# A change to a kernel

A Trainium2 kernel in raw Bass. Each change is traced through the code before it is run; then its result is given, and at the end why.

## The inputs

From the reference program:

~~~python
D_MODEL = 1024
BATCH = 1
SEQ = 256
DEPTH = 2
DEC_BATCH = 8
DEC_SEQ = 8
PAST_LEN = 2048
PAGE_SIZE = 128
GLA_HEADS = 4
GLA_DK = D_MODEL // 16
GLA_DV = D_MODEL // 8
GLA_LOWRANK = 16
GLA_TAU = 16.0
RET_HEADS = 4
RET_DK = D_MODEL // 16
RET_DV = D_MODEL // 8
ROPE_BASE = 10000.0
MIX_CHUNK = 32
XA_HEADS = 4
XA_DH = D_MODEL // 8
MEM_LEN = 256
D_FF = ((8 * D_MODEL // 3 + 255) // 256) * 256
CONV_W = 3
NORM_EPS = 1e-6
N_BRANCH = 3
SPLIT_SIZES = (GLA_HEADS * GLA_DK, GLA_HEADS * GLA_DK, GLA_HEADS * GLA_DV, GLA_HEADS * GLA_DV, GLA_LOWRANK,
               RET_HEADS * RET_DK, RET_HEADS * RET_DK, RET_HEADS * RET_DV, RET_HEADS * RET_DV,
               XA_HEADS * XA_DH, N_BRANCH * D_MODEL)
IN_COLS = sum(SPLIT_SIZES)
kernel_name = 'gla_retnet_memxattn_convffn_step'
~~~

The reference program's inputs, by name, type and shape:

~~~text
x_prompt: float32 [1, 256, 1024]
x_sample: float32 [8, 8, 1024]
mem_prompt: float32 [1, 256, 1024]
state_gla: float32 [2, 8, 4, 64, 128]
state_ret: float32 [2, 8, 4, 64, 128]
state_ffn_conv: float32 [2, 8, 2, 2816]
cache_mem_k: float32 [2, 8, 256, 4, 128]
cache_mem_v: float32 [2, 8, 256, 4, 128]
norm1_g: float32 [2, 1024]
w_in: float32 [2, 1024, 6672]
gla_a_up: float32 [2, 16, 256]
gla_a_b: float32 [2, 256]
gla_onorm_g: float32 [2, 512]
ret_gnorm_g: float32 [2, 512]
mem_norm_g: float32 [2, 1024]
w_mem_kv: float32 [2, 1024, 1024]
w_br_gla: float32 [2, 512, 1024]
w_br_ret: float32 [2, 512, 1024]
w_br_xa: float32 [2, 512, 1024]
b_gate: float32 [2, 3072]
w_out: float32 [2, 1024, 1024]
norm2_g: float32 [2, 1024]
w_up: float32 [2, 1024, 5632]
conv_w: float32 [2, 3, 2816]
conv_b: float32 [2, 2816]
w_down: float32 [2, 2816, 1024]
final_g: float32 [1024]
~~~

## The kernel

This version passes the check below. Parts that the changes do not touch are left out, as marked.

~~~python
import math
from contextlib import ExitStack
import concourse.bass as bass
import numpy as np
from concourse import mybir
D_MODEL, SEQ, DEPTH, DEC_BATCH, DEC_SEQ, PAST = 1024, 256, 2, 8, 8, 2048
HEADS, DK, DV, LOWRANK, CHUNK, MEM = 4, 64, 128, 16, 32, 256
D_FF, CONV_W, ROPE_BASE = 2816, 3, 10000.0
P = 128
KT_ = D_MODEL // P
NS = DEC_BATCH * DEC_SEQ
T = SEQ + NS
# ... lines 13 to 16 left out
UW = 8 * P
XSCALE = float(DV) ** -0.5
U_PAR, U_MK, U_MV, U_GA, U_XQ, U_QK, U_GV, U_RV, U_SIL, U_GATE = 0, 1, 5, 9, 10, 14, 22, 26, 30, 38
U_BR, U_OUT, U_UP1, U_DN1, U_UP2, U_DN2, UNITS = 62, 74, 82, 106, 118, 138, 148
C_N1, C_N2, C_MN, C_BG, C_CW, C_CB, C_AB, C_ON, C_GN, C_AU = 0, 8, 16, 24, 48, 114, 136, 138, 142, 146
C_CS = C_AU + 256
NPAR = C_CS + FT * 16
K_ID, K_ONE, K_CEN, K_PERM, K_MASK, K_COS, K_SIN = 0, 128, 256, 384, 512, 832, 1152
K_DQ, K_DK, K_RST, K_DE, K_BM, K_CM, NCON = 1472, 2112, 2752, 3072, 3076, 3084, 3088
def build_trunk(nc, w, x_in, mem_in, cache_k, cache_v, st_in, consts, final_g,
# ... lines 27 to 31 left out
    with ctx:
        def sb(name, shape, dt=f32):
            return ctx.enter_context(nc.sbuf_tensor(name, shape, dt))
        def sem(name):
            return ctx.enter_context(nc.semaphore(name))
        raw = sb("raw", [P, 4, UW])
        whi = sb("whi", [P, 4, UW], f32r)
        wlo = sb("wlo", [P, 2, UW], f32r)
        x = sb("x", [P, KT_, T])
        hh = sb("hh", [P, KT_, T], f32r)
        hl = sb("hl", [P, KT_, T], f32r)
        oh = sb("oh", [P, 12, T], f32r)
        ol = sb("ol", [P, 12, T], f32r)
        par = sb("par", [P, NPAR])
# ... lines 46 to 48 left out
        rmem_t = sb("rmem_t", [P, 16])
# ... lines 50 to 61 left out
        def at(o, *dims):
            n = math.prod(dims)
            v = arena[:, o:o + n]
            if len(dims) == 2:
                v = v.rearrange("p (a b) -> p a b", a=dims[0])
            if len(dims) == 3:
                v = v.rearrange("p (a b c) -> p a b c", a=dims[0], b=dims[1])
            return v
        o_qk = ar(8 * T)
# ... lines 71 to 73 left out
        memraw = at(o_v, KT_, MEM)
# ... lines 75 to 85 left out
        s0 = at(o_s + 1024, 2, 8, P)
# ... lines 87 to 92 left out
        pT = at(o_g + 8448, 2, 2, MEM)
        sS = at(o_g + 9472, 512)
        zsb, tmpa, ln1 = at(o_sil, 2, T), at(o_sil + 2 * T, 2, T), at(o_sil + 4 * T, 2, T)
        bcum, eb = at(o_sil + 6 * T, 2, T), at(o_gn, 2, T)
        enb, ee = at(o_sil + 2 * T, 2, T), at(o_sil + 4 * T, 2, T)
        rt = at(o_gn + 2 * T, 2, T)
        osb, gsq, gri, of_ = at(o_gn, 2 * T), at(o_gn + 2 * T, 2 * T), at(o_ke, 2 * T), at(o_ke + 2 * T, 2 * T)
        PART = (slice(0, 2 * SEQ), slice(2 * SEQ, 2 * T))
# ... lines 101 to 106 stand in the diff
        AP_ = 258 + 80
        apad = [at(o_g + i * 340, 340) for i in range(2)]
        cc = [[at(o_g + 700 + (3 * i + k) * 340, 340) for k in range(3)] for i in range(2)]
        gg = [at(o_g + 2800 + i * 340, 340) for i in range(2)]
        ff, tb = at(o_g + 3500, 2, T), at(o_g + 3500 + 2 * T, 2, T)
        ident, ones, cent, perm = (con[:, k:k + P] for k in (K_ID, K_ONE, K_CEN, K_PERM))
        pb = [ctx.enter_context(nc.psum_tensor(f"bank{i}", [P, 512], f32)) for i in range(8)]
        A, C, B = pb[0:2], pb[2:4], pb[4:8]
        RB = [A[0], A[1], B[3]]
        loaded = [sem(f"unit_loaded{i}") for i in range(4)]
        hi_ready, lo_ready, unit_done = sem("hi_ready"), sem("lo_ready"), sem("unit_done")
        x_in_s, con_s, mem_s, fg_s = sem("x_loaded"), sem("consts_loaded"), sem("mem_loaded"), sem("final_g_loaded")
        cache_s = [sem(f"cache_loaded{i}") for i in range(4)]
        st_s = [sem(f"state_loaded{i}") for i in range(2)]
# ... lines 121 to 127 stand in the diff
        xscore, xmax, xexp, xp_ready = sem("xscores_done"), sem("xmax_ready"), sem("xexp_ready"), sem("xprobs_ready")
        xpt, xpt_ready, xo_done, xoh, xol = sem("xprobs_turned"), sem("xprobsT_ready"), sem("xout_done"), sem("xout_hi"), sem("xout_lo")
        xk_used, xv_used, xst = sem("cache_k_used"), sem("cache_v_used"), sem("sample_scoresT_ready")
        z_done, ln_ready, b_ready, eb_ready = sem("z_done"), sem("ln_ready"), sem("cumsum_ready"), sem("decays_ready")
        rot_done, rot_used, ke_ready, qd_ready = sem("rot_done"), sem("rot_used"), sem("kend_ready"), sem("qdkd_ready")
        v_ready, kt_done, kt_ready, ktm_ready, ktc_ready = (sem(n) for n in ("v_ready", "kendT_done", "kendT_ready", "kendT_of_batches", "kendT_of_chunks"))
        up_done, sc_done, scm_ready, s_ready = sem("chunk_updates_done"), sem("scores_done"), sem("scores_masked"), sem("states_ready")
        o_done, us_done, snew = sem("o_done"), sem("sample_updates_done"), sem("sample_states_new")
        osb_ready, xc_done, gsq_ready, gss_done, gsr_ready = sem("o_copied"), sem("o_centred"), sem("o_squared"), sem("o_square_summed"), sem("o_rms_ready")
        of_ready, ohr, olr = sem("o_final"), sem("o_hi_ready"), sem("o_lo_ready")
        sig_ready, sil_ready = sem("sigmoid_ready"), sem("silu_ready")
        br_used, mg_ready, mgh, mgl = sem("branch_products_used"), sem("merged_ready"), sem("merged_hi"), sem("merged_lo")
        x_ready = sem("x_updated")
        ap_ready = sem("a_scaled")
# ... lines 142 to 147 stand in the diff
        ACT_PER, DVE_PER = PER["act"], PER["dve"]
        act_n, dve_n = [0], [0]
        block = ctx.enter_context(nc.Block())
        @block.sync
        def _(sp):
            sp.dma_start(con[:, 0:K_MASK], consts[:, 0:K_MASK]).then_inc(mat_s, 16)
            for j in range(2):
                sp.dma_start(memraw[:, 4 * j:4 * j + 4, :], mem_in[:, 4 * j:4 * j + 4, :]).then_inc(mem0_s[j], 16)
# ... lines 156 to 163 left out
            with sp.Fori(1, DEPTH * UNITS // 4) as i:
                for s in range(4):
                    src = w[sp.snap(i * 4 + s)]
                    sp.wait_ge(hi_ready, i * 4 + s - 3)
                    sp.wait_ge(lo_ready, i * 4 + s - 3)
                    sp.dma_start(raw[:, s, :], src).then_inc(loaded[s], 16)
        @block.gpsimd
        def _(pool):
            def lo(u, s, l, iv=0):
                pool.wait_ge(hi_ready, l * UNITS + iv + u + 1)
                pool.wait_ge(unit_done, l * UNITS + iv + u - 1)
                pool.tensor_tensor(out=wlo[:, s % 2, :], in0=raw[:, s, :], in1=whi[:, s, :].bitcast(f32),
                                   op=ALU.subtract).then_inc(lo_ready, 1)
# ... lines 177 to 182 stand in the diff
                lo(2, 2, l)
                lo(3, 3, l)
                with pool.Fori(1, UNITS // 4) as i:
                    for s in range(4):
                        lo(s, s, l, i * 4)
        @block.scalar
        def _(act):
            l = [0]
            def link(ins):
                act_n[0] += 1
                ins.then_inc(act_c, 1)
                return ins
            def wait_chain():
                act.wait_ge(act_c, l[0] * ACT_PER + act_n[0])
            def hi(u, iv=0):
                s = u % 4
                act.wait_ge(loaded[s], (l[0] * UNITS + iv + (u - s)) * 4 + 16)
                if not (isinstance(iv, int) and iv + u < 4):
                    act.wait_ge(unit_done, l[0] * UNITS + iv + u - 3)
                nc.scalar.activation(whi[:, s, :], raw[:, s, :], ACT.Copy).then_inc(hi_ready, 1)
            def done(u, iv=0):
                act.wait_ge(unit_done, l[0] * UNITS + iv + u + 1)
            def squares(j, base):
                act.wait_ge(sq_used, l[0] * 16 + base + j - 1)
                nc.scalar.activation(sq[:, j % 2, :], x[:, j, :], ACT.Square).then_inc(sq_ready, 1)
# ... lines 208 to 211 left out
            for j in range(KT_):
# ... lines 213 to 215 left out
                nc.scalar.activation(sq[:, j % 2, 0:MEM], memraw[:, j, :], ACT.Square).then_inc(sq_ready, 1)
            act.wait_ge(sq_used, 8)
            nc.scalar.activation(rs[:, 0:MEM], B[0][:, 0:MEM], ACT.Sqrt, bias=zp[:, 0:1], scale=1.0 / D_MODEL).then_inc(rs_ready, 1)
            act.wait_ge(x_in_s, 32)
            for j in range(4):
                act.wait_ge(sq_used, 8 + j - 1)
# ... lines 222 to 229 stand in the diff
                nc.scalar.activation(par[:, :], raw[:, 0, 0:NPAR], ACT.Copy).then_inc(hi_ready, 1)
# ... lines 231 to 240 stand in the diff
                hi(3)
                for m in (6, 7):
                    act.wait_ge(x_ready, lv * 24 + 16 + m + 1)
                    squares(m, 8)
                hi(4)
                done(U_MK)
                hi(U_MK + 4)
                rms(C[1], lv * 16 + 16)
# ... lines 249 to 252 left out
                act.dma_start(mk_out[lv], memK).then_inc(out_s["mk"], 16)
                act.wait_ge(rmt_ready, 1)
                for u in range(U_MV, U_GA):
                    done(u)
                    if u == U_GA - 1:
                        for mtile in range(2):
                            nc.scalar.activation(memV[:, mtile, :], B[mtile][:, :], ACT.Copy, scale=rmem_t[:, 8 * mtile:8 * mtile + 1]).then_inc(memv_ready, 1)
                    hi(u + 4)
                    for j in (2 * (u - U_MV), 2 * (u - U_MV) + 1):
                        act.wait_ge(hf_ready, lv * 8 + j + 1)
                        nc.scalar.activation(oh[:, j, :], hf[:, j, :], ACT.Copy).then_inc(hh_ready, 1)
                act.wait_ge(memv_ready, lv * 2 + 2)
                act.dma_start(mv_out[lv], memV).then_inc(out_s["mv"], 16)
                done(U_GA)
                nc.scalar.activation(tmpa[0:LOWRANK, 0, :], A[U_GA % 2][0:LOWRANK, 0:T], ACT.Copy).then_inc(evac, 1)
                hi(U_GA + 4)
                for h in range(4):
                    u = U_XQ + h
                    done(u)
                    nc.scalar.activation(xq[:, h, :], A[u % 2][:, 0:T], ACT.Copy).then_inc(evac, 1)
# ... lines 273 to 361 left out
                for u in (U_GV + 2, U_GV + 3):
                    done(u)
                    if u == U_RV - 1:
                        for a in range(3):
                            nc.scalar.activation(vt[:, 0, a, :], B[a][:, :], ACT.Copy).then_inc(v_ready, 1)
# ... lines 367 to 369 left out
                for u in range(U_RV, U_SIL):
                    done(u)
                    if u == U_SIL - 1:
                        for a in range(3):
                            nc.scalar.activation(vt[:, 1, a, :], RB[a][:, :], ACT.Copy).then_inc(v_ready, 1)
                    hi(u + 4)
                    for p in ((0, 1, 2), (3,), (), ())[u - U_RV]:
                        act.wait_ge(kt_done, lv * 4 + p + 1)
                        nc.scalar.activation(kT[:, p].rearrange("p a b -> p (a b)"), B[p % 3][:, 0:3 * P], ACT.Copy).then_inc(kt_ready, 1)
# ... lines 379 to 382 left out
                act.wait_ge(out_s["mk"], lv * 16 + 16)
                act.wait_ge(out_s["mv"], lv * 16 + 16)
                act.wait_ge(xol, lv * 5 + 5)
                for p in range(2):
                    act.dma_start(s0[:, p], st_in[lv, p]).then_inc(st_s[p], 16)
                def gated(u):
                    done(u)
                    if u < U_GATE:
                        i = u - U_SIL
                        nc.scalar.activation(sil[:, i, :], A[u % 2][:, 0:T], ACT.Sigmoid).then_inc(sig_ready, 1)
                    else:
                        j = u - U_GATE
                        nc.scalar.activation(G[:, j, :], A[u % 2][:, 0:T], ACT.Sigmoid,
                                             bias=par[:, C_BG + j:C_BG + j + 1]).then_inc(evac, 1)
                    hi(u + 4)
                for p in range(4):
                    u = U_SIL + 8 * p
                    gated(u)
                    gated(u + 1)
# ... lines 402 to 431 stand in the diff
                        act.dma_start(s0[:, p], st_in[lv, p + 2]).then_inc(st_s[p], 16)
                for mp in range(4):
                    for b in range(3):
                        hi_u = U_BR + 3 * mp + b
                        done(hi_u)
                        hi(hi_u + 4)
                    for mm in range(2):
                        m = 2 * mp + mm
                        act.wait_ge(mg_ready, lv * 8 + m + 1)
                        nc.scalar.activation(oh[:, m, :], mf[:, m, :], ACT.Copy).then_inc(mgh, 1)
                for m in range(KT_):
# ... lines 443 to 446 left out
                    nc.scalar.activation(hh[:, m, :], x[:, m, :], ACT.Copy, scale=par[:, C_N2 + m:C_N2 + m + 1]).then_inc(hh_ready, 1)
                    squares(m, 16)
                rms(B[3], lv * 16 + 24)
                def ups(u0, n, j0):
                    with act.Fori(0, n // 2) as i:
                        for s in range(2):
# ... lines 453 to 456 left out
                            nc.scalar.activation(sv[:, :, 0:2], par[:, bass.ds(k * 16 + C_CS, 16)].rearrange("p (b t) -> p b t", b=8),
                                                 ACT.Copy).then_inc(a_ready, 1)
# ... lines 459 to 466 left out
                            hi(u + 5, i * 4)
                            act.wait_ge(f_ready, lv * FT + i * 2 + (j0 + s + 1) + 8)
                            nc.scalar.activation(oh[:, i * 2 + s, :], ff[:, s, :], ACT.Copy).then_inc(fh_ready, 1)
                ups(U_UP1, FA, 0)
                for u in range(U_DN1, U_UP2):
                    done(u)
                    hi(u + 4)
                ups(U_UP2, FB, FA)
# ... lines 475 to 485 stand in the diff
                act.wait_ge(out_s["conv"], lv * 16 + 16)
                act.wait_ge(mem_s, lv * 16 + 16)
                act.wait_ge(out_s["sst0"], lv * 32 + 32)
                act.wait_ge(out_s["sst1"], lv * 32 + 32)
                assert act_n[0] == ACT_PER
            l[0] = DEPTH
            for m in range(4, KT_):
# ... lines 493 to 501 stand in the diff
            V = nc.vector
            def link(ins):
                dve_n[0] += 1
                ins.then_inc(dve_c, 1)
                dve.wait_ge(dve_c, l[0] * DVE_PER + dve_n[0])
            V.memset(zp[:, 0:1], EPS).then_inc(prol, 1)
            V.memset(zp[:, 1:2], GEPS).then_inc(prol, 1)
# ... lines 509 to 514 stand in the diff
            dve.wait_ge(x_in_s, 32)
            dve.sem_inc(x_ready, 24)
            for e in range(2):
                V.memset(qz[64 - 64 * e:128 - 64 * e, e, :], 0.0).then_inc(qz_zero, 1)
            dve.sem_inc(f_ready, 8)
            def inverse_rms(rv):
                dve.wait_ge(rs_ready, rv)
                link(V.reciprocal(rs[:, :], rs[:, :]))
            def norm(gain, hv, xh, xl):
                for j in range(KT_ + 1):
                    if j < KT_:
                        V.scalar_tensor_tensor(out=hf[:, j, :], in0=x[:, j, :], scalar=gain[:, j:j + 1], in1=rs[:, :],
                                               op0=ALU.mult, op1=ALU.mult).then_inc(hf_ready, 1)
                    if j and xh is not None:
                        dve.wait_ge(hh_ready, hv + j)
                        V.tensor_tensor(out=xl[:, j - 1, :], in0=hf[:, j - 1, :], in1=xh[:, j - 1, :].bitcast(f32),
                                        op=ALU.subtract).then_inc(hl_ready, 1)
# ... lines 532 to 541 stand in the diff
                    dve.wait_ge(unit_done, lv * UNITS + U_MK + h + 1)
                    V.tensor_tensor(out=memK[:, h, :], in0=A[(U_MK + h) % 2][:, 0:MEM], in1=rmem[:, :], op=ALU.mult).then_inc(memk_ready, 1)
                norm(par[:, C_N1:C_N1 + 8], lv * 16, oh, ol)
                def xmaxes(e):
                    dve.wait_ge(xscore, lv * 5 + e + 1)
                    bank = B[e] if e < 4 else C[1]
                    link(V.tensor_reduce(out=sml[:, 4 * e:4 * e + 2], in_=bank[:, :].rearrange("p (a m) -> p a m", a=2),
                                         axis=AX.X, op=ALU.max))
                    V.tensor_scalar(sml[:, 4 * e + 2:4 * e + 4], sml[:, 4 * e:4 * e + 2], -XSCALE, None, ALU.mult).then_inc(xmax, 1)
# ... lines 551 to 559 left out
                def xlo(e):
# ... lines 561 to 565 left out
                    V.tensor_tensor(out=o, in0=i0, in1=i1.bitcast(f32), op=ALU.subtract).then_inc(xol, 1)
# ... lines 567 to 625 left out
                def silu(i):
                    dve.wait_ge(sig_ready, lv * 8 + i + 1)
                    V.scalar_tensor_tensor(out=sil[:, i, :], in0=sil[:, i, :], scalar=par[:, C_ON + i:C_ON + i + 1],
                                           in1=A[(U_SIL + i) % 2][:, 0:T], op0=ALU.mult, op1=ALU.mult).then_inc(sil_ready, 1)
                def pair_operands(p):
# ... lines 631 to 634 left out
                    for a in range(2):
                        V.tensor_tensor(out=kTc[:, 4 * a:4 * a + 4, :], in0=kT[:, p, a:a + 1, :].to_broadcast([P, 4, P]),
                                        in1=con[:, K_CM:K_CM + 4].rearrange("p (b o) -> p b o", o=1).to_broadcast([P, 4, P]),
                                        op=ALU.mult).then_inc(ktc_ready, 1)
                    V.tensor_tensor(out=kTm[64:128, :, :], in0=kT[64:128, p, 2:3, :].to_broadcast([64, 8, P]),
                                    in1=con[64:128, K_BM:K_BM + 8].rearrange("p (b o) -> p b o", o=1).to_broadcast([64, 8, P]),
                                    op=ALU.mult).then_inc(ktm_ready, 1)
# ... lines 642 to 645 left out
                for p in range(4):
# ... lines 647 to 649 left out
                    if p:
                        dve.wait_ge(out_s["pst"], lv * 64 + p * 16)
# ... lines 652 to 666 left out
                    dve.sem_inc(carrier, 1)
                    for e in range(2):
                        V.copy_predicated(scm[:, e * SEQ:(e + 1) * SEQ], mask[:, 0:SEQ], C[0][:, e * SEQ:(e + 1) * SEQ]).then_inc(scm_ready, 1)
                        V.copy_predicated(scm[:, 2 * SEQ + e * NS:2 * SEQ + (e + 1) * NS], mask[:, SEQ:T],
                                          C[1][:, e * NS:(e + 1) * NS]).then_inc(scm_ready, 1)
                    if p == 0:
# ... lines 673 to 691 stand in the diff
                        dve.wait_ge(gsr_ready, lv * 8 + 2 * p + j + 1)
                        link(V.reciprocal(gri[:, PART[j]], gri[:, PART[j]]))
                        if p == 0 and j == 0:
                            silu(6)
                        link(V.tensor_tensor(out=of_[:, PART[j]], in0=C[j][:, 0:2 * (SEQ, NS)[j]], in1=gri[:, PART[j]], op=ALU.mult))
                        V.tensor_tensor(out=heads(of_[:, PART[j]]), in0=heads(of_[:, PART[j]]), in1=sil[:, 2 * p:2 * p + 2, TOK[j]],
                                        op=ALU.mult).then_inc(of_ready, 1)
                    if p == 0:
                        silu(7)
                    for j in range(2):
                        dve.wait_ge(ohr, lv * 8 + 2 * p + j + 1)
                        V.tensor_tensor(out=hl[:, 2 * p:2 * p + 2, TOK[j]], in0=heads(of_[:, PART[j]]), in1=hh[:, 2 * p:2 * p + 2, TOK[j]].bitcast(f32),
                                        op=ALU.subtract).then_inc(olr, 1)
                dve.wait_ge(evac, lv * EVACS + 37)
                BR = [A, C, B]
                for mp in range(4):
                    for b in range(3):
                        dve.wait_ge(unit_done, lv * UNITS + U_BR + 3 * mp + b + 1)
                        for mm in range(2):
                            m = 2 * mp + mm
                            V.tensor_tensor(out=(acc if b == 0 else mt)[:, mm, :], in0=BR[b][mm][:, 0:T], in1=G[:, 8 * b + m, :],
                                            op=ALU.mult).then_inc(br_used, 1)
                        dve.wait_ge(br_used, lv * 24 + 6 * mp + 2 * b + 2)
# ... lines 715 to 717 left out
                        if b == 2:
# ... lines 719 to 721 left out
                            for mm in range(2):
                                m = 2 * mp + mm
                                dve.wait_ge(mgh, lv * 8 + m + 1)
                                V.tensor_tensor(out=ol[:, m, :], in0=mf[:, m, :], in1=oh[:, m, :].bitcast(f32),
                                                op=ALU.subtract).then_inc(mgl, 1)
                for m in range(KT_):
                    dve.wait_ge(unit_done, lv * UNITS + U_OUT + m + 1)
                    V.tensor_tensor(out=x[:, m, :], in0=x[:, m, :], in1=A[m % 2][:, 0:T], op=ALU.add).then_inc(x_ready, 1)
                    dve.wait_ge(x_ready, lv * 24 + 24 + m + 1)
                    dve.wait_ge(hh_ready, lv * 16 + 8 + m + 1)
                    V.scalar_tensor_tensor(out=hl[:, m, :], in0=x[:, m, :], scalar=par[:, C_N2 + m:C_N2 + m + 1],
                                           in1=hh[:, m, :].bitcast(f32), op0=ALU.mult, op1=ALU.subtract).then_inc(hl_ready, 1)
# ... lines 734 to 736 left out
                def ups(j0, n, banks, u0):
                    base = dve_n[0]
                    dve.sem_inc(carrier, 1)
                    with dve.Fori(0, n // 2) as i:
# ... lines 741 to 743 left out
                        for s in range(2):
# ... lines 745 to 767 left out
                            V.tensor_tensor(out=ol[:, i * 2 + s, :], in0=ff[:, s, :], in1=oh[:, i * 2 + s, :].bitcast(f32),
                                            op=ALU.subtract).then_inc(fl_ready, 1)
                            dve.wait_ge(fl_ready, lv * FT + i * 2 + (j0 + s + 1))
                    dve_n[0] = base + 10 * (n // 2)
                def downs(u_q0, u_q1, banks):
                    for q, u in ((0, u_q0), (1, u_q1)):
                        dve.wait_ge(unit_done, lv * UNITS + u)
# ... lines 775 to 788 left out
        def _(pe):
            l = [0]
            MM = nc.tensor.matmul
            def ready(u, iv=0):
                pe.wait_ge(hi_ready, l[0] * UNITS + iv + u + 1)
                pe.wait_ge(lo_ready, l[0] * UNITS + iv + u + 1)
            def three(out, s, c, n, xh, xl, first, last, flip=False):
                wh, wl = whi[:, s % 4, c:c + n], wlo[:, s % 2, c:c + n]
                prods = ((wh, xh), (wh, xl), (wl, xh))
                for i, (a, b) in enumerate(prods):
                    if flip:
                        a, b = b, a
                    r = MM(out, a, b, start=first and i == 0, stop=last and i == 2, skip_group_check=True)
                return r
            def wait_bank(u):
                if U_MK + 2 <= u < U_MV:
                    pe.wait_ge(memk_ready, l[0] * 4 + u - 2)
                elif u == U_GA:
                    pe.wait_ge(memk_ready, l[0] * 4 + 4)
# ... lines 808 to 814 stand in the diff
                    pe.wait_ge(evac, l[0] * EVACS + 13 + u - U_GATE - 1)
                elif U_OUT <= u < U_OUT + 2:
                    pe.wait_ge(br_used, l[0] * 24 + 24)
                elif U_OUT + 2 <= u < U_UP1:
                    pe.wait_ge(x_ready, l[0] * 24 + 24 + u - U_OUT - 1)
            def unit(u, xh, xl, n, first_wait=None, small=None):
                wait_bank(u)
                ready(u)
                for k in range(KT_):
                    if first_wait is not None:
                        pe.wait_ge(first_wait[0], first_wait[1] + k + 1)
                    wh, wl, o = whi[:, u % 4, k * P:(k + 1) * P], wlo[:, u % 2, k * P:(k + 1) * P], A[u % 2][:, 0:n]
                    for i, (a, b) in enumerate(((wh, xh), (wh, xl), (wl, xh))):
                        r = MM(o, a, b[:, k, 0:n], start=k == 0 and i == 0, stop=k == KT_ - 1 and i == 2, skip_group_check=True)
                        if small is not None and k * 3 + i < 23:
                            small(k * 3 + i)
                r.then_inc(unit_done, 1)
            def vunit(u, i, xh, xl, toks, banks, small=None):
                ready(u)
                for kk in range(2):
                    k = 2 * i + kk
                    wh, wl = whi[:, u % 4, kk * 512:(kk + 1) * 512], wlo[:, u % 2, kk * 512:(kk + 1) * 512]
                    for a, t0 in enumerate(toks):
                        for j, (x_, w_) in enumerate(((xh, wh), (xl, wh), (xh, wl))):
                            r = MM(banks[a][:, :], x_[:, k, t0:t0 + P], w_, start=k == 0 and j == 0, stop=k == KT_ - 1 and j == 2,
                                   skip_group_check=True)
                            n = kk * 3 * len(toks) + 3 * a + j
                            if small is not None and n < 17:
                                small(n)
                r.then_inc(unit_done, 1)
# ... lines 845 to 850 stand in the diff
            for j in range(4):
                sumsq(j, 8 + j + 1, C[1])
            pe.wait_ge(prol, 3)
            for a in range(2):
                r = MM(B[1][:, 8 * a:8 * a + 8], rmem[:, a * P:(a + 1) * P], ident[:, 0:8], start=True, stop=True, skip_group_check=True)
            r.then_inc(rmt_done, 1)
            with pe.Fori(0, DEPTH) as lv:
# ... lines 858 to 865 stand in the diff
                for i in range(4):
                    vunit(U_MV + i, i, hh, hl, (0, P), B)
                unit(U_GA, oh, ol, T, (hl_ready, lv * 16))
                for h in range(4):
                    unit(U_XQ + h, oh, ol, T)
                pe.wait_ge(memv_ready, lv * 2 + 2)
                pe.wait_ge(evac, lv * EVACS + 5)
                for e in range(4):
                    for a in range(2):
                        r = MM(B[e][:, a * MEM:(a + 1) * MEM], xq[:, e, a * P:(a + 1) * P], memK[:, e, :], start=True, stop=True,
                               skip_group_check=True)
# ... lines 877 to 941 left out
                pe.wait_ge(xol, lv * 5 + 3)
# ... lines 943 to 955 left out
                pe.wait_ge(evac, lv * EVACS + 13)
                pe.wait_ge(xol, lv * 5 + 4)
# ... lines 958 to 962 left out
                for i in range(4):
                    vunit(U_RV + i, i, oh, ol, toks, RB, lambda n: sample_values(2 * i, n))
                    if i == 0:
                        pe.wait_ge(v_ready, lv * 6 + 3)
                        for p in range(3):
                            turn_keys(p)
# ... lines 969 to 975 stand in the diff
                    if i >= 2 * NCH:
                        return
                    c, e = i // 2, i % 2
                    h = 2 * (p % 2) + e
                    r = MM(B[c // 4][64 * e:64 * e + 64, (c % 4) * P:(c % 4) * P + P], kTc[:, c, 64 * e:64 * e + 64],
                           vt[:, p // 2, c // 4, h * P:(h + 1) * P], start=True, stop=True, skip_group_check=True)
                    if i == 2 * NCH - 1:
                        r.then_inc(up_done, 1)
                def sample_update(p, i):
                    if i >= 2 * DEC_BATCH:
                        return
                    b, e = i // 2, i % 2
                    h = 2 * (p % 2) + e
                    r = MM(B[2 + b // 4][64 * e:64 * e + 64, (b % 4) * P:(b % 4) * P + P], kTm[64:128, b, 64 * e:64 * e + 64],
                           vt[64:128, p // 2, 2, h * P:(h + 1) * P], start=True, stop=True, skip_group_check=True, tile_position=(64, 64 * e))
                    if i == 2 * DEC_BATCH - 1:
                        r.then_inc(us_done, 1)
                def output(p, i):
                    if i < 6:
                        e, a = i % 2, i // 2
                        h = 2 * (p % 2) + e
                        if a < 2:
                            o, t0 = C[0][:, e * SEQ + a * P:e * SEQ + (a + 1) * P], e * SEQ + a * P
                            MM(o, vt[:, p // 2, a, h * P:(h + 1) * P], scm[:, t0:t0 + P], start=i == 0, stop=False, skip_group_check=True)
                        else:
                            t0 = 2 * SEQ + e * NS
                            MM(C[1][:, e * NS:(e + 1) * NS], vt[:, p // 2, 2, h * P:(h + 1) * P], scm[:, t0:t0 + NS], start=e == 0, stop=False,
                               skip_group_check=True)
                    elif i < 6 + NCH - 1:
                        c = i - 5
                        MM(heads(C[0][:, :])[:, :, c * CHUNK:(c + 1) * CHUNK], S[:, c - 1, :], qz[:, :, c * CHUNK:(c + 1) * CHUNK],
                           start=False, stop=c == NCH - 1, skip_group_check=True)
                    elif i < 6 + NCH - 1 + DEC_BATCH:
                        b = i - 6 - NCH + 1
                        r = MM(heads(C[1][:, 0:2 * NS])[:, :, 8 * b:8 * b + 8], s0[:, p % 2, b, :], qz[:, :, SEQ + 8 * b:SEQ + 8 * b + 8],
                               start=False, stop=b == 7, skip_group_check=True)
# ... lines 1012 to 1018 stand in the diff
                    pe.wait_ge(ktc_ready, lv * 8 + 2 * p + 2)
                    gated(u, lambda i: chunk_update(p, i))
# ... lines 1021 to 1056 stand in the diff
                        for mm in range(2):
                            for k in range(4):
                                xh, xl = (oh[:, 8 + k, :], ol[:, 8 + k, :]) if b == 2 else (hh[:, 4 * b + k, :], hl[:, 4 * b + k, :])
                                r = three(BR[b][mm][:, 0:T], u, (mm * 4 + k) * P, P, xh, xl, k == 0, k == 3)
                        r.then_inc(unit_done, 1)
                for m in range(KT_):
                    unit(U_OUT + m, oh, ol, T, (mgl, lv * 8) if m == 0 else None)
                    if m:
                        sumsq(m - 1, lv * 16 + 16 + m, B[3])
                def up_unit(u, i, bank, first=False):
# ... lines 1067 to 1073 left out
                    r.then_inc(unit_done, 1)
# ... lines 1075 to 1078 left out
                def ups(u0, n, j0, banks, peel):
# ... lines 1080 to 1083 left out
                    pe.sem_inc(carrier, 1)
# ... lines 1085 to 1087 left out
                def downs(u0, n, j0, banks, sums):
                    u = u0
                    for q in range(2):
                        for i in range(n // 2):
# ... lines 1092 to 1099 left out
                            r.then_inc(unit_done, 1)
                            u += 1
                            if sums and q == 1 and i < 4:
                                if i == 0:
                                    pe.wait_ge(x_ready, lv * 24 + 24 + 20)
                                sumsq(i, lv * 16 + 24 + i + 1, C[1])
                AC = [A[0], A[1], C[0], C[1]]
                ups(U_UP1, FA, 0, AC, True)
                downs(U_DN1, FA, 0, [B, AC], False)
                pe.wait_ge(x_ready, lv * 24 + 24 + 12)
# ... lines 1110 to 1119 stand in the diff
    c[:, K_ID:K_ID + P] = np.eye(P)
    c[:, K_ONE:K_ONE + P] = 1.0
    c[:, K_CEN:K_CEN + P] = np.eye(P) - 1.0 / P
    for m in range(P):
        if m % DK < DK // 2:
# ... lines 1125 to 1152 left out
def stream(i, a):
# ... lines 1154 to 1156 left out
    at = np.cumsum([0] + sizes)
    col = {n: w_in[:, at[j]:at[j + 1]] for j, n in enumerate(names)}
    par = np.zeros((P, UW), np.float32)
    by = lambda v: v.reshape(-1, P).T
# ... lines 1161 to 1182 left out
def kernel(**inputs):
# ... lines 1184 to 1207 left out
    sst = r["sst_out"].reshape(DEPTH, 2, 2, P, DEC_BATCH, DV).transpose(1, 0, 4, 2, 3, 5).reshape(2, DEPTH, DEC_BATCH, HEADS, DK, DV)
# ... lines 1209 to 1215 left out
~~~

## The check

Each version is built for the chip and then run in the instruction-level simulator with its race detector on. The run must end, and the outputs must be finite and agree with the reference within bounds. A version can fail by a data race, a semaphore race, a deadlock, NaN or inf, wrong values, a read of memory that it has not written, or a refusal by the build. The simulator fills memory that was never written with NaN and refuses most reads of bytes that still belong to an earlier tile.

## Change 1, to the kernel above

~~~diff
--- before.py
+++ after.py
@@ -101,6 +101,7 @@
         TOK = (slice(0, SEQ), slice(SEQ, T))
         def heads(v):
             return v.rearrange("p (e t) -> p e t", e=2)
+        memg = at(o_qk, 4, MEM)
         sq, hf = at(o_gn, 2, T), at(o_qk, 8, T)
         acc, mt = at(o_ke, 2, T), at(o_kt, 2, T)
         mf = at(o_qk, 8, T)
@@ -121,7 +122,7 @@
         out_s = {n: sem(f"stored_{n}") for n in ("mk", "mv", "pst", "sst0", "sst1", "conv", "y")}
         sq_ready, sq_used = sem("square_ready"), sem("square_summed")
         rs_ready, hf_ready, hh_ready, hl_ready = sem("rms_ready"), sem("normed_ready"), sem("normed_hi_ready"), sem("normed_lo_ready")
-        mh_ready, ml_ready = sem("mem_hi_ready"), sem("mem_lo_ready")
+        mh_ready, mg_mem, ml_ready, ml2_ready = sem("mem_hi_ready"), sem("mem_scaled"), sem("mem_lo_ready"), sem("mem_lo_ready_second_half")
         memk_ready, rmt_done, rmt_ready = sem("memk_ready"), sem("mem_rms_turned"), sem("mem_rms_by_row")
         evac = sem("scalar_evacuated")
         memv_ready = sem("memv_ready")
@@ -142,6 +143,7 @@
         a_ready, c_ready, g_ready, f_ready, fh_ready, fl_ready = (sem(n) for n in ("conv_state_in_place", "conv_ready", "gelu_ready", "ff_ready", "ff_hi", "ff_lo"))
         act_c, dve_c = sem("scalar_chain"), sem("vector_chain")
         prol = sem("prologue_done")
+        last_done = sem("layer_units_done")
         mat_s, mem0_s = sem("matrices_loaded"), [sem(f"first_memory_loaded{i}") for i in range(2)]
         qz_ready, qz_zero = sem("padded_queries_ready"), sem("queries_padded_with_zeros")
         carrier = sem("wait_carrier")
@@ -177,6 +179,14 @@
             with pool.Fori(0, DEPTH) as l:
                 pool.wait_ge(hi_ready, l * UNITS + 1)
                 pool.sem_inc(lo_ready, 1)
+                for j in range(4):
+                    pool.wait_ge(mh_ready, l * 8 + j + 1)
+                    pool.tensor_tensor(out=memg[:, j, :], in0=memraw[:, j, :], in1=par[:, C_MN + j:C_MN + j + 1].to_broadcast([P, MEM]),
+                                       op=ALU.mult).then_inc(mg_mem, 1)
+                    pool.wait_ge(mg_mem, l * 4 + j + 1)
+                    pool.tensor_tensor(out=hl[:, j, 0:MEM], in0=memg[:, j, :], in1=hh[:, j, 0:MEM].bitcast(f32),
+                                       op=ALU.subtract).then_inc(ml_ready, 1)
+                pool.wait_ge(last_done, l + 1)
                 pool.wait_ge(hi_ready, l * UNITS + 2)
                 pool.tensor_tensor(out=wlo[:, 1, :], in0=raw[:, 1, :], in1=whi[:, 1, :].bitcast(f32),
                                    op=ALU.subtract).then_inc(lo_ready, 1)
@@ -222,8 +232,6 @@
                 nc.scalar.activation(sq[:, j % 2, :], x[:, j, :], ACT.Square).then_inc(sq_ready, 1)
             act.wait_ge(rs_ready, 1)
             act.wait_ge(prol, 3)
-            act.wait_ge(rmt_done, 1)
-            nc.scalar.activation(rmem_t[:, :], B[1][:, 0:16], ACT.Copy).then_inc(rmt_ready, 1)
             with act.Fori(0, DEPTH) as lv:
                 l[0] = lv
                 act.wait_ge(loaded[0], (lv * UNITS) * 4 + 16)
@@ -231,10 +239,11 @@
                 for b in range(4):
                     act.dma_start(cache[:, b, :], cache_k[lv, b]).then_inc(cache_s[b], 16)
                 hi(1)
-                hi(2)
                 act.wait_ge(hi_ready, lv * UNITS + 1)
                 for j in range(KT_):
                     nc.scalar.activation(hh[:, j, 0:MEM], memraw[:, j, :], ACT.Copy, scale=par[:, C_MN + j:C_MN + j + 1]).then_inc(mh_ready, 1)
+                act.wait_ge(last_done, lv + 1)
+                hi(2)
                 for m in (4, 5):
                     act.wait_ge(x_ready, lv * 24 + 16 + m + 1)
                     squares(m, 8)
@@ -402,30 +411,30 @@
                     act.wait_ge(s_ready, lv * 4 + p + 1)
                     act.dma_start(pst_out[lv, p], S[:, NCH - 1, :]).then_inc(out_s["pst"], 16)
                     gated(u + 2)
+                    gated(u + 3)
+                    act.wait_ge(o_done, lv * 4 + p + 1)
+                    for j in range(2):
+                        if p < 2:
+                            nc.scalar.activation(gsq[:, PART[j]], C[j][:, 0:2 * (SEQ, NS)[j]], ACT.Square).then_inc(gsq_ready, 1)
+                        else:
+                            nc.scalar.activation(osb[:, PART[j]], C[j][:, 0:2 * (SEQ, NS)[j]], ACT.Copy).then_inc(osb_ready, 1)
+                    gated(u + 4)
                     if p >= 2:
-                        act.wait_ge(o_done, lv * 4 + p + 1)
+                        act.wait_ge(xc_done, lv * 2 + p - 1)
                         for j in range(2):
-                            nc.scalar.activation(osb[:, PART[j]], C[j][:, 0:2 * (SEQ, NS)[j]], ACT.Copy).then_inc(osb_ready, 1)
-                    gated(u + 3)
-                    if p < 2:
-                        act.wait_ge(o_done, lv * 4 + p + 1)
-                    else:
-                        act.wait_ge(xc_done, lv * 2 + p - 1)
-                    for j in range(2):
-                        nc.scalar.activation(gsq[:, PART[j]], C[j][:, 0:2 * (SEQ, NS)[j]], ACT.Square).then_inc(gsq_ready, 1)
-                    gated(u + 4)
-                    act.wait_ge(snew, lv * 4 + p + 1)
-                    act.dma_start(sst_out[lv, p], s0[:, p % 2]).then_inc(out_s[f"sst{p % 2}"], 16)
+                            nc.scalar.activation(gsq[:, PART[j]], C[j][:, 0:2 * (SEQ, NS)[j]], ACT.Square).then_inc(gsq_ready, 1)
+                    gated(u + 5)
                     act.wait_ge(gss_done, lv * 4 + p + 1)
                     for j in range(2):
                         nc.scalar.activation(gri[:, PART[j]], B[2 + j][:, 0:2 * (SEQ, NS)[j]], ACT.Sqrt, scale=1.0 / DV,
                                              bias=zp[:, 0:1] if p < 2 else zp[:, 1:2]).then_inc(gsr_ready, 1)
-                    gated(u + 5)
+                    act.wait_ge(snew, lv * 4 + p + 1)
+                    act.dma_start(sst_out[lv, p], s0[:, p % 2]).then_inc(out_s[f"sst{p % 2}"], 16)
                     gated(u + 6)
+                    gated(u + 7)
                     for j in range(2):
                         act.wait_ge(of_ready, lv * 8 + 2 * p + j + 1)
                         nc.scalar.activation(hh[:, 2 * p:2 * p + 2, TOK[j]], heads(of_[:, PART[j]]), ACT.Copy).then_inc(ohr, 1)
-                    gated(u + 7)
                     act.wait_ge(out_s["pst"], lv * 64 + p * 16 + 16)
                     if p < 2:
                         act.wait_ge(out_s[f"sst{p}"], lv * 32 + 16)
@@ -475,11 +484,11 @@
                 act.wait_ge(fh_ready, lv * FT + FT)
                 act.dma_start(conv_out[lv], cout[:, :, :]).then_inc(out_s["conv"], 16)
                 act.dma_start(memraw, mem_in).then_inc(mem_s, 16)
-                for u in range(U_DN2, UNITS):
+                for u in range(U_DN2, UNITS - 2):
                     done(u)
                     if u + 4 < UNITS:
                         hi(u + 4)
-                    if U_DN2 + 4 <= u < UNITS - 2:
+                    if U_DN2 + 4 <= u:
                         m = u - U_DN2 - 4
                         act.wait_ge(x_ready, lv * 24 + 24 + 16 + m + 1)
                         squares(m, 24)
@@ -493,9 +502,10 @@
                 act.wait_ge(x_ready, DEPTH * 24 + 16 + m + 1)
                 squares(m, 8)
             rms(C[1], DEPTH * 16 + 16)
-            act.wait_ge(hf_ready, DEPTH * 8 + 8)
-            act.dma_start(y_out, hf).then_inc(out_s["y"], 16)
-            act.wait_ge(out_s["y"], 16)
+            for lo_, hi_ in ((0, 5), (5, KT_)):
+                act.wait_ge(hf_ready, DEPTH * 8 + hi_)
+                act.dma_start(y_out[:, lo_:hi_, :], hf[:, lo_:hi_, :]).then_inc(out_s["y"], 16)
+            act.wait_ge(out_s["y"], 32)
         @block.vector
         def _(dve):
             l = [0]
@@ -509,6 +519,8 @@
             dve.wait_ge(rs_ready, 1)
             V.reciprocal(rmem[:, :], rs[:, 0:MEM]).then_inc(prol, 1)
             dve.wait_ge(prol, 3)
+            dve.wait_ge(rmt_done, 1)
+            V.tensor_copy(rmem_t[:, :], B[1][:, 0:16]).then_inc(rmt_ready, 1)
             dve.wait_ge(mat_s, 16)
             dve.wait_ge(con_s, 16)
             dve.wait_ge(fg_s, 16)
@@ -532,10 +544,10 @@
             with dve.Fori(0, DEPTH) as lv:
                 l[0] = lv
                 dve.wait_ge(hi_ready, lv * UNITS + 1)
-                for j in range(KT_):
+                for j in range(4, KT_):
                     dve.wait_ge(mh_ready, lv * 8 + j + 1)
                     V.scalar_tensor_tensor(out=hl[:, j, 0:MEM], in0=memraw[:, j, :], scalar=par[:, C_MN + j:C_MN + j + 1],
-                                           in1=hh[:, j, 0:MEM].bitcast(f32), op0=ALU.mult, op1=ALU.subtract).then_inc(ml_ready, 1)
+                                           in1=hh[:, j, 0:MEM].bitcast(f32), op0=ALU.mult, op1=ALU.subtract).then_inc(ml2_ready, 1)
                 for h in range(4):
                     if h == 3:
                         inverse_rms(lv * 2 + 2)
@@ -673,19 +685,19 @@
                         for i in range(1, 4):
                             silu(i)
                     dve.wait_ge(us_done, lv * 4 + p + 1)
+                    dve.wait_ge(o_done, lv * 4 + p + 1)
                     for b in range(DEC_BATCH):
                         upd = B[2 + b // 4][:, (b % 4) * P:(b % 4) * P + P]
                         dec = zdec[:, p, b:b + 1] if p < 2 else con[:, K_DE + 2 * (p - 2) + 1:K_DE + 2 * (p - 2) + 2]
                         i = V.scalar_tensor_tensor(out=s0[:, p % 2, b, :], in0=s0[:, p % 2, b, :], scalar=dec, in1=upd, op0=ALU.mult, op1=ALU.add)
-                        if b < 7:
-                            link(i)
-                        else:
+                        if b == DEC_BATCH - 1:
                             i.then_inc(snew, 1)
                     if p == 0:
                         silu(4)
-                        silu(5)
                     if p < 3:
                         pair_operands(p + 1)
+                    if p == 0:
+                        silu(5)
                     if p:
                         dve.wait_ge(olr, lv * 8 + 2 * p)
                     for j in range(2):
@@ -808,7 +820,7 @@
                 elif U_XQ < u < U_GV:
                     pe.wait_ge(evac, l[0] * EVACS + u - U_GA - 1)
                 elif U_SIL <= u < U_SIL + 2:
-                    pe.wait_ge(evac, l[0] * EVACS + 13)
+                    pe.wait_ge(v_ready, l[0] * 6 + 4 + u - U_SIL)
                 elif U_SIL + 2 <= u < U_GATE + 2:
                     pe.wait_ge(sil_ready, l[0] * 8 + u - U_SIL - 1)
                 elif U_GATE + 2 <= u < U_BR:
@@ -845,6 +857,7 @@
             def sumsq(j, n, bank, width=T):
                 pe.wait_ge(sq_ready, n)
                 MM(bank[:, 0:width], ones, sq[:, j % 2, 0:width], start=j == 0, stop=j == KT_ - 1).then_inc(sq_used, 1)
+            pe.sem_inc(last_done, 1)
             pe.wait_ge(mat_s, 16)
             for j in range(KT_):
                 sumsq(j, j + 1, B[0], MEM)
@@ -858,8 +871,23 @@
                 l[0] = lv
                 pe.wait_ge(hi_ready, lv * UNITS + 1)
                 pe.sem_inc(unit_done, 1)
+                pe.wait_ge(hi_ready, lv * UNITS + U_MK + 1)
+                for k in range(KT_):
+                    if k < 4:
+                        pe.wait_ge(ml_ready, lv * 4 + k + 1)
+                    else:
+                        pe.wait_ge(ml2_ready, lv * 4 + k - 3)
+                    for xm in (hh, hl):
+                        MM(A[U_MK % 2][:, 0:MEM], whi[:, U_MK, k * P:(k + 1) * P], xm[:, k, 0:MEM], start=k == 0 and xm is hh, stop=False,
+                           skip_group_check=True)
+                pe.wait_ge(lo_ready, lv * UNITS + U_MK + 1)
+                for k in range(KT_):
+                    r = MM(A[U_MK % 2][:, 0:MEM], wlo[:, U_MK, k * P:(k + 1) * P], hh[:, k, 0:MEM], start=False, stop=k == KT_ - 1,
+                           skip_group_check=True)
+                r.then_inc(unit_done, 1)
                 for h in range(4):
-                    unit(U_MK + h, hh, hl, MEM, (ml_ready, lv * 8) if h == 0 else None)
+                    if h:
+                        unit(U_MK + h, hh, hl, MEM)
                     if h < 2:
                         sumsq(4 + 2 * h, lv * 16 + 13 + 2 * h, C[1])
                         sumsq(5 + 2 * h, lv * 16 + 14 + 2 * h, C[1])
@@ -969,7 +997,6 @@
                     if i == 1:
                         pe.wait_ge(kt_ready, lv * 4 + 1)
                         turn_keys(3)
-                pe.wait_ge(v_ready, lv * 6 + 6)
                 def gated(u, small=None):
                     unit(u, oh, ol, T, small=small)
                 def chunk_update(p, i):
@@ -1012,7 +1039,6 @@
                         if b == 7:
                             r.then_inc(o_done, 1)
                 pe.wait_ge(qz_zero, 2)
-                pe.wait_ge(xol, lv * 5 + 5)
                 for p in range(4):
                     u = U_SIL + 8 * p
                     pe.wait_ge(kt_ready, lv * 4 + 4)
@@ -1021,36 +1047,40 @@
                     pe.wait_ge(qz_ready, lv * 8 + 2 * p + 2)
                     if p:
                         pe.wait_ge(of_ready, lv * 8 + 2 * p)
+                    else:
+                        pe.wait_ge(xol, lv * 5 + 5)
                     for a in range(2):
                         MM(heads(C[0][:, :])[:, :, a * P:(a + 1) * P], kd[:, p, a * P:(a + 1) * P], qz[:, :, a * P:(a + 1) * P],
                            start=True, stop=True, skip_group_check=True)
                     MM(heads(C[1][:, 0:2 * NS]), kd[:, p, T - P:T], qz[:, :, SEQ:T], start=True, stop=True,
                        skip_group_check=True).then_inc(sc_done, 1)
                     gated(u + 1)
+                    pe.wait_ge(ktm_ready, lv * 4 + p + 1)
+                    pe.wait_ge(v_ready, lv * 6 + 6)
+                    gated(u + 2, lambda i: sample_update(p, i))
                     pe.wait_ge(s_ready, lv * 4 + p + 1)
                     pe.wait_ge(st_s[p % 2], lv * 32 + 16 * (1 + p // 2))
                     pe.wait_ge(scm_ready, lv * 16 + 4 * p + 4)
-                    gated(u + 2, lambda i: output(p, i))
-                    pe.wait_ge(ktm_ready, lv * 4 + p + 1)
-                    gated(u + 3, lambda i: sample_update(p, i))
+                    gated(u + 3, lambda i: output(p, i))
+                    gated(u + 4)
                     if p >= 2:
                         pe.wait_ge(osb_ready, lv * 4 + 2 * (p - 2) + 2)
                         MM(C[0][:, :], cent, osb[:, PART[0]], start=True, stop=True)
                         MM(C[1][:, 0:2 * NS], cent, osb[:, PART[1]], start=True, stop=True).then_inc(xc_done, 1)
-                    gated(u + 4)
+                    gated(u + 5)
                     pe.wait_ge(snew, lv * 4 + p + 1)
                     pe.wait_ge(gsq_ready, lv * 8 + 2 * p + 2)
                     MM(B[2][:, :], ones, gsq[:, PART[0]], start=True, stop=True)
                     MM(B[3][:, 0:2 * NS], ones, gsq[:, PART[1]], start=True, stop=True).then_inc(gss_done, 1)
-                    gated(u + 5)
                     gated(u + 6)
                     gated(u + 7)
                 BR = [A, C, B]
                 pe.wait_ge(evac, lv * EVACS + 37)
-                pe.wait_ge(olr, lv * 8 + 8)
                 for mp in range(4):
                     for b in range(3):
                         u = U_BR + 3 * mp + b
+                        if mp == 0 and b < 2:
+                            pe.wait_ge(olr, lv * 8 + 4 * b + 4)
                         if mp:
                             pe.wait_ge(br_used, lv * 24 + 6 * (mp - 1) + 2 * b + 2)
                         ready(u)
@@ -1110,10 +1140,12 @@
                 ups(U_UP2, FB, FA, B, False)
                 pe.wait_ge(x_ready, lv * 24 + 24 + 16)
                 downs(U_DN2, FB, FA, [AC, B], True)
+                pe.wait_ge(unit_done, (lv + 1) * UNITS)
+                pe.sem_inc(last_done, 1)
             for m in range(4, KT_):
                 sumsq(m, DEPTH * 16 + 8 + m + 1, C[1])
 EVACS = 37
-PER = {"act": 6, "dve": 234}
+PER = {"act": 6, "dve": 206}
 def constants():
     c = np.zeros((P, NCON), np.float64)
     r = np.arange(P)
~~~

### Trace

1. Inventory, in diff order.
- `memg`: new arena view at `o_qk`, 4×256 floats.
- Semaphores `mg_mem`, `ml2_ready`, `last_done` are added.
- Pool takes over low parts `hl[:, 0..3]`, then waits `last_done`.
- ACT loses the `rmem_t` copy, and `hi(2)` moves behind `last_done`.
- ACT's gated loop is reordered (`gsq`, `osb`, `gri`, sst store, `ohr`).
- The tail loop stops at `UNITS - 2`; the y store is split 5+3.
- DVE copies `rmem_t` from B[1], makes low parts 4..7, waits `o_done`, drops seven links per p, and moves `silu(5)`.
- PE: `v_ready` in `wait_bank`, `last_done`, U_MK unrolled, `sample_update` moved to u+2 and `output` to u+3, `xol`/`olr` waits moved.
- PER dve goes 234 to 206.

2. Who else uses the bytes of `memg`? `qd`, `hf` and `mf` share `o_qk`; 1024 floats fit in 8·T = 2560. The old `mf` readers finish long before: ACT passes `act.wait_ge(fh_ready, lv * FT + FT)` at layer end, downstream of the merge, and Pool starts after `mh_ready`, a later ACT instruction. The next writer is `norm` on DVE, after `unit_done ... U_MK + h + 1`; PE finishes U_MK only after all four `ml_ready`, so Pool has read `memg` by then. The cache is loaded at layer start and used after `hf` is written, so it has to be disjoint from `hf`, hence from `memg`.

3. Are Pool's operands legal and ready? All are in SBUF; Pool already writes f32r with `wlo`; `par[...]` is broadcast [P,1] to [P,256]. `mh_ready` l*8+j+1 follows the `par` copy and the memraw load on ACT. The write then read of `memg` has `pool.wait_ge(mg_mem, l * 4 + j + 1)` between, which the Trainium skill's GPSIMD page asks for only across cores, so it is covered. `hl`'s old readers, the up units, end before `fh_ready` reaches its full count.

4. Counts of the split. Pool gives 4 `ml_ready` per layer; PE waits lv*4+1..4. DVE gives 4 `ml2_ready` for j=4..7; PE waits lv*4+k-3, so k=4 gives 1 and k=7 gives 4. Layer 1 runs 5..8 on each. The counts agree.

5. `last_done`: PE adds 1 at the start; after layer 0 it waits `unit_done` 148 and adds another. Layer 0 waits ask 1, layer 1 waits ask 2. Only PE increments it. The sequencer-side increment is safe because the `unit_done` wait precedes it. That wait also orders the next `pe.sem_inc(unit_done, 1)` behind unit 147's increment, the order formerly given by ACT's dropped `done(147)`.

6. What did `done(146)`, `done(147)` guard on ACT? `hi(147)` is issued at u=143 and the squares for m=0..3 at u=142..145, so nothing is lost in the loop. Early work in the next layer: `hi(1)` has no `unit_done` wait of its own (`iv + u < 4`), but the loop's last `done(145)` waits `unit_done` 146, unit 145, the last user of slot 1. `hi(2)` has none either and stands behind the `last_done` wait. The `hh` writes do not meet the down units, which are fed from `oh`/`ol` (the lines inside `downs` are left out). Pool's `wlo[:, 1]` was last read by unit 147; `pool.wait_ge(last_done, l + 1)` covers it.

7. Could it deadlock there? PE's 146 and 147 need `hi` up to 147, issued, and `lo` from Pool before its next layer. Their sums need squares 0..3, issued. Then `last_done` frees ACT and Pool. ACT's `mh_ready` comes before its `last_done` wait, so Pool and PE are fed. No cycle.

8. U_MK's bank A[1]: DVE read it as AC in the q=0 downs; PE passed `x_ready` lv*24+24+20 in the q=1 downs, at least the four q=0 updates. The new matmuls use `whi[:, 1]` and `wlo[:, 1]`, start once at k=0 with `hh`, stop at the last low product: 24 products, one group.

9. `rmem_t` on DVE: needs `rmt_done`; PE needs `prol` 3 and four squares of x, none waiting on a later DVE line. B[1] is next written by U_MV, after PE waited on later DVE increments (`ml2_ready`, `memk_ready`); the Trainium skill's PSUM page calls these queues strict FIFO, and the VectorE page has the pipe empty between ops. ACT waits `rmt_ready` before use.

10. p loop, PE at p=0. U_SIL writes A[0]: `v_ready` lv*6+4 means RB[0]=A[0] is copied out; U_SIL+1 asks 5, A[1]. Evac 13 was already waited for. The chunk updates write B[0], B[1]; `kt_ready` lv*4+4 clears the turned keys. `sample_update` writes B[2], B[3]: B[2] by `kt_ready`, B[3]=RB[2] by `v_ready` 6 on the line before. At p≥1 the ACT Sqrt reads of B[2], B[3] precede `of_ready` lv*8+2p, waited before the scores. `xol` 5 now follows `gated(U_SIL)`, which reads `oh`/`ol` 0..7, and still precedes the C writes; where sample values are written is left out.

11. `output` now comes after `sample_update`, so `us_done` no longer implies that s0, S, `scm` and `qz` have been read. DVE overwrites s0 next: is it guarded? `dve.wait_ge(o_done, lv * 4 + p + 1)` stands before the update and before `pair_operands(p + 1)`. The interleave gives indices 0..22; output needs 21, sample update 16.

12. Dropped links: 7×4=28, 234−28=206. The eight updates touch distinct b slices, none reads another's result. `snew` on b=7 covers the earlier seven by in-order VectorE completion. Later `link(V.reciprocal(...))` waits still separate the `sil` writes from their reading.

13. Waits of silu at p=0. Unit u+5 needs `sil_ready` 4, u+6 needs 5, u+7 needs 6. DVE gives silu 1..3 after the scores are masked, 4 after s0, 5 after `pair_operands(1)`. silu(5) needs ACT's gated(u+5), whose unit needs only silu(3). silu(6) sits after the first `gsr_ready`; PE sums squares after u+5, ACT roots before gated(u+6). silu(7) follows gated(u+7), now ahead of ACT's `of_ready` wait; the `of_ready` increments precede it on DVE. Every edge points backward.

14. p=2: ACT copies `osb` after u+3, PE centres after u+4, ACT squares after `xc_done` lv*2+1, PE sums after u+5. `gsq` reuse waits on `gss_done` of p=1. At p=3 the sst store is issued after `snew`, and its completion is awaited at layer end.

15. `olr`: b=0 reads `hl` 0..3, count 4 covers p=0,1; b=1 reads 4..7 and writes C, count 8 covers p=3's read of C. A is free by evac 37. b=2 follows both. The y halves wait hf_ready 16+5 and 16+8; one semaphore, awaited only at 32.

16. Weighing: no count, bank or ordering failed. The riskiest new access is DVE's in-place s0 update against PE's output reads, closed by the `o_done` wait; next is Pool's `wlo[:, 1]`, closed by `last_done`. What remains is unseen arena layout and lines inside `pair_operands`. The forecast is that the version passes.

Verdict before the run: it passes the check (chance of passing: 86 in 100).

### Result

The version failed with a semaphore race.

~~~text
SemaphoreRace: Pool (I-124) increments semaphore 105:lo_ready from 148 to 149 and is not ordered after SP (I-7364)'s wait for it >= 147, which can be met by Pool (I-203) (incremented it to 147) and also by this update: on hardware the wait may pass after either.
~~~

## Trying a fix

SP's wait for `lo_ready` >= 147 is `i * 4 + s - 3` at i=37, s=2: the reload of `raw` slot 2 after unit 146. I-203 is Pool's low part of that unit; I-124, from 148 to 149, is `pool.sem_inc(lo_ready, 1)` of layer 1. Its only guard is `hi_ready` 149. ACT's `par` copy gives that, and used to follow `done(147)`, hence both last low parts. With the loop cut to `UNITS - 2`, ACT stops at `done(145)`, so the sequencer's increment can overtake Pool's two last subtractions. The increment must follow counts 147 and 148. A Pool wait for `l * UNITS` supplies that; waiting for `last_done` there would hold back the memory work the change moved forward. PE's like increment of `unit_done` already has such a wait.

~~~diff
--- before.py
+++ after.py
@@ -179,4 +179,5 @@
             with pool.Fori(0, DEPTH) as l:
                 pool.wait_ge(hi_ready, l * UNITS + 1)
+                pool.wait_ge(lo_ready, l * UNITS)
                 pool.sem_inc(lo_ready, 1)
                 for j in range(4):
~~~

Layer 0 asks for 0 and passes at once. Layer 1 asks for 148, which Pool's own issued low parts reach without anything from the next layer, so no cycle arises and no count changes. The increment to 149 then follows every increment SP's waits for 147 and 148 count. The remaining risk is a second fault hidden by this one, in the earlier `par`, `hh` or cache writes or in the reordered p loop. Chance of passing: 82 in 100.

The patched version passed the check.

The pass bears out the cause and the one-line repair. The added wait orders the `sem_inc` after the last two subtractions, which is a cure and no more order than needed; the patched version was not run on a chip. It gives up only Pool's chance to issue its first memory product behind a running subtraction, and keeps that work ahead of `last_done`. Waiting for ACT's `done(147)` again would also serve, but takes back a part of the change.

## Why change 1 failed

For a wait for at least a count, an uncounted increment is safe when ordered after the wait or after the increments it counted; this one was ordered after neither. Before the change, PE's `lo_ready` wait for unit 147, followed by ACT's `done(147)`, gave that order. That PE wait is read from the left-out lines of `downs`: unit 147 uses `wlo`, so it has to wait for its low part. The Trainium skill's PSUM page says that a sequencer-only increment can fire while earlier engine work is in flight, so a chip is exposed too.

The trace in hindsight. Step 6 went wrong. It asked "What did `done(146)`, `done(147)` guard on ACT?" and answered "nothing is lost in the loop", having looked at `hi(147)`, the squares and the reuse of weight slots. It did not ask which other engines took their order from ACT's next `hi_ready`.

Step 5 saw the twin on PE: it noted that the `unit_done` wait replaced the order "formerly given by ACT's dropped `done(147)`", yet never carried that to `lo_ready`. Step 6's "`pool.wait_ge(last_done, l + 1)` covers it" holds for `wlo[:, 1]`, but that wait stands after the `sem_inc`.

Step 16's "no count, bank or ordering failed" falls with it: the counts were right, and an ordering was lost.

To carry over. When a change drops waits at a loop's end, check every bare `sem_inc` at the next trip's head, on every engine downstream, against each earlier wait for at least a count on that same semaphore that could also be met by this update: the `sem_inc` must still be ordered either after that wait or after the increments that the wait counts.
